# A change to a kernel

A Trainium2 kernel in Tile. Each change is traced through the code before it is run; then its result is given, and at the end why.

## The inputs

From the reference program:

~~~python
D_MODEL = 1024
BATCH = 1
SEQ = 2048
DEPTH = 1
CHUNK = 64
D_MIX = D_MODEL
D_LRU = D_MIX // 2
D_ATTN = D_MIX - D_LRU
HEAD_DIM = 64
N_ATTN_HEADS = D_ATTN // HEAD_DIM
LRU_BLOCKS = 8
LRU_BLOCK_W = D_LRU // LRU_BLOCKS
CONV_W = 4
LRU_C = 8.0
Q_BLOCK = 128
N_IN = 2 * D_LRU + 4 * D_ATTN + N_ATTN_HEADS
DEEPNORM_ALPHA = (2.0 * DEPTH) ** 0.25
DEEPNORM_BETA = (8.0 * DEPTH) ** -0.25
LN_EPS = 1e-5
NEG_INF = -1e30
kernel_name = "hymba_rglru_fox_adaln_deepnorm"
_first_inputs = setup_inputs
_narrow_inputs = setup_inputs
~~~

The reference program's inputs, by name, type and shape:

~~~text
x: float32 [1, 2048, 1024]
c: float32 [1, 1024]
w_ada: float32 [1, 1024, 3072]
b_ada: float32 [1, 3072]
w_in: float32 [1, 1024, 3080]
b_fgate: float32 [1, 8]
conv_w: float32 [1, 4, 512]
conv_b: float32 [1, 512]
w_gate_a: float32 [1, 8, 64, 64]
b_gate_a: float32 [1, 512]
w_gate_x: float32 [1, 8, 64, 64]
b_gate_x: float32 [1, 512]
lru_lambda: float32 [1, 512]
norm_lru: float32 [1, 512]
norm_attn: float32 [1, 512]
w_out: float32 [1, 1024, 1024]
ln_gain: float32 [1, 1024]
ln_bias: float32 [1, 1024]
~~~

## The kernel

This version passes the check below. Parts that the changes do not touch are left out, as marked.

~~~python
import math
from contextlib import ExitStack
import concourse.bass as bass
import concourse.tile as tile
from concourse import mybir
from concourse.bass_isa import ReduceOp
from concourse.masks import make_identity
from concourse._compat import with_exitstack
F16 = mybir.dt.float16
F32 = mybir.dt.float32
F32R = mybir.dt.float32r
AF = mybir.ActivationFunctionType
ALU = mybir.AluOpType
AX = mybir.AxisListType
PSUM = bass.MemoryType.PSUM
DRAM = bass.MemoryType.DRAM
P = 128
S = 2048
D = 1024
C = 512
H = 8
DH = 64
KT = D // P
TT = S // P
NC = 4
CH = 512
EPS = 1e-5
ALPHA = 2.0 ** 0.25
TINY = 1e-30
RS = 2.0 ** 10
LN64 = 6.0 * math.log(2.0)
@with_exitstack
def hybrid_mixer(
# ... lines 34 to 37 left out
    w_ada: bass.AP,
    b_ada: bass.AP,
    w_in: bass.AP,
    b_fgate: bass.AP,
# ... lines 42 to 49 left out
    norm_attn: bass.AP,
    w_out: bass.AP,
    ln_gain: bass.AP,
    ln_bias: bass.AP,
    out: bass.AP,
    dbg=None,
):
# ... lines 57 to 59 left out
    w_ada = w_ada[0]
    w_in = w_in[0]
    w_out = w_out[0]
    con = ctx.enter_context(tc.tile_pool(name="con", bufs=1))
    sb = ctx.enter_context(tc.tile_pool(name="sb", bufs=1))
    dr = ctx.enter_context(tc.tile_pool(name="dr", bufs=1, space=DRAM))
    def cst(shape, name, dt=F32):
        return con.tile(shape, dt, name=name, tag=name)
    def big(shape, dt, name):
        return sb.tile(shape, dt, name=name, tag="S", bufs=5)
    def r4(shape, name, dt=F32):
        return sb.tile(shape, dt, name=name, tag="r4", bufs=7)
    def t2(shape, name, dt=F32):
        return sb.tile(shape, dt, name=name, tag="t2", bufs=10)
    def sm(shape, name, dt=F32):
        return sb.tile(shape, dt, name=name, tag="sm", bufs=32)
    def mm(o, l, r, st, sp, chk=False):
        nc.tensor.matmul(o, lhsT=l, rhs=r, start=st, stop=sp, skip_group_check=chk)
    kd = dr.tile([H, P, S], F16, name="kd", tag="kd")
    kb = dr.tile([H, 68, S], F16, name="kb", tag="kb")
    vd = dr.tile([S, C], F32, name="vd", tag="vd")
    yf = dr.tile([4, P, S], F32, name="yf", tag="yf")
    qd = dr.tile([H, P, S], F16, name="qd", tag="qd")
    zd = dr.tile([S, C], F32, name="zd", tag="zd")
    yd = dr.tile([4, P, 2, S], F16, name="yd", tag="yd")
    wod = dr.tile([KT, P, 2, D], F16, name="wod", tag="wod")
    ident = cst([P, P], "ident")
    make_identity(nc, ident)
    ident16 = cst([P, P], "ident16", F16)
    nc.vector.tensor_copy(ident16, ident)
    identb = cst([P, P], "identb", F16)
    nc.vector.tensor_scalar(identb, ident, 32768.0, None, ALU.mult)
    ones = cst([P, P], "ones")
    nc.vector.memset(ones, 1.0)
    scr = r4([P, P], "scr")
    nc.vector.memset(scr, 0.0)
    nc.gpsimd.affine_select(out=scr, in_=scr, compare_op=ALU.is_ge, fill=-60000.0, base=0,
                            pattern=[[-1, P]], channel_multiplier=1)
    maskn = cst([P, P], "maskn", F16)
    nc.vector.tensor_copy(maskn, scr)
    tri = cst([P, P], "tri")
    nc.gpsimd.affine_select(out=tri, in_=ones, compare_op=ALU.is_ge, fill=0.0, base=0,
                            pattern=[[1, P]], channel_multiplier=-1)
    epsc = cst([P, 1], "epsc")
# ... lines 104 to 106 left out
    NV = 72
    vrow = r4([NV, P], "vrow")
    parts = [(c, 8), (b_ada, 24), (conv_w, 16), (conv_b, 4), (b_gate_a, 4), (b_gate_x, 4),
             (lru_lambda, 4), (norm_lru, 4), (norm_attn, 4)]
    o = 0
    for ap, n in parts:
        flat = ap[0] if len(ap.shape) == 2 else ap[0].rearrange("k n -> (k n)")
        nc.scalar.dma_start(vrow[o:o + n, :], flat.rearrange("(a b) -> a b", b=P))
        o += n
    bfg = cst([P, H], "bfg")
    nc.scalar.dma_start(bfg, b_fgate.partition_broadcast(P) if len(b_fgate.shape) == 1 else b_fgate[0].partition_broadcast(P))
    def all_max(col):
        r = sm([P, 1], "am")
        nc.gpsimd.partition_all_reduce(r, col, channels=P, reduce_op=ReduceOp.max)
        return r
    def absmax_of(src, axis=AX.X):
        col = sm([P, 1], "amc")
        nc.vector.tensor_reduce(out=col, in_=src, axis=axis, op=ALU.max, apply_absolute_value=True)
        r = all_max(col)
        g = sm([P, 1], "amg")
        nc.vector.tensor_scalar(g, r, TINY, None, ALU.max)
        return g
    hT_ctx = ExitStack()
    ps1 = ExitStack()
    pj = ps1.enter_context(tc.tile_pool(name="pj", bufs=4, space=PSUM))
    pg = ps1.enter_context(tc.tile_pool(name="pg", bufs=2, space=PSUM))
    pt = ps1.enter_context(tc.tile_pool(name="pt", bufs=2, space=PSUM))
    vcol = cst([P, NV], "vcol")
    pv = pt.tile([P, CH], F32, name="pv", tag="pt")
# ... lines 136 to 140 left out
    g_col = vcol[:, 64:72]
    cact = cst([P, KT], "cact")
    nc.scalar.activation(cact, c_col, AF.Silu)
    w_ada_v = w_ada.rearrange("(k p) n -> k p n", p=P)
    def ada_acc(col0, name):
        acc = r4([P, D], name)
        for k in range(KT):
            w = r4([P, D], "wada")
            nc.sync.dma_start(w, w_ada_v[k, :, col0:col0 + D])
            if k == 0:
                nc.vector.tensor_scalar(acc, w, cact[:, 0:1], None, ALU.mult)
            else:
                nc.vector.scalar_tensor_tensor(acc, w, cact[:, k:k + 1], acc, ALU.mult, ALU.add)
        return acc
    def ada_cols(acc):
        ps = pt.tile([P, CH], F32, name="pada", tag="pt")
        for m in range(KT):
            mm(ps[:, m:m + 1], acc[:, m * P:(m + 1) * P], ones[:, 0:1], m == 0, m == KT - 1, True)
        return ps
    def ln_stats(halves, eps):
        st = sm([P, 2, 6], "bst")
# ... lines 162 to 164 left out
        nc.vector.bn_aggr(mv, st)
        ve = sm([P, 1], "ve")
        nc.vector.tensor_scalar(ve, mv[:, 1:2], eps, None, ALU.add)
        rs = sm([P, 1], "rs")
        nc.gpsimd.tensor_tensor(out=rs, in0=ve, in1=mhalf[:, 0:1], op=ALU.pow)
        nm = sm([P, 1], "nm")
        nc.vector.scalar_tensor_tensor(nm, mv[:, 0:1], -1.0, rs, ALU.mult, ALU.mult)
        return rs, nm
    def load_x(ci):
        xs = []
        for i in range(4):
            t = ci * 4 + i
            hv = [t2([P, CH], f"xt{g}") for g in range(2)]
            for g in range(2):
                nc.sync.dma_start(hv[g], x[t * P:(t + 1) * P, g * CH:(g + 1) * CH])
            xs.append(hv)
        return xs
    def norm_x(xs):
        for hv in xs:
            rs, nm = ln_stats(hv, EPS)
            for g in range(2):
                nc.gpsimd.tensor_scalar(hv[g], hv[g], rs, nm, ALU.mult, ALU.add)
    a_scale = ada_acc(D, "acc_scale")
    Acol = cst([P, KT], "Acol")
    ps = ada_cols(a_scale)
    nc.vector.scalar_tensor_tensor(Acol, ps[:, 0:KT], 1.0, bada_col[:, 8:16], ALU.add, ALU.add)
    xs = load_x(0)
    norm_x(xs)
    a_shift = ada_acc(0, "acc_shift")
    Bcol = cst([P, KT], "Bcol")
    ps = ada_cols(a_shift)
    nc.vector.tensor_tensor(Bcol, ps[:, 0:KT], bada_col[:, 0:8], ALU.add)
    ma = sm([P, 1], "ma")
    nc.vector.tensor_reduce(out=ma, in_=Acol, axis=AX.X, op=ALU.max, apply_absolute_value=True)
    mb = sm([P, 1], "mb")
    nc.vector.tensor_reduce(out=mb, in_=Bcol, axis=AX.X, op=ALU.max, apply_absolute_value=True)
    bd = sm([P, 1], "bd")
    nc.vector.scalar_tensor_tensor(bd, ma, 32.0, mb, ALU.mult, ALU.add)
    bda = all_max(bd)
    ish = cst([P, 1], "ish")
    nc.vector.tensor_scalar(ish, bda, TINY, 2.0 ** -14, ALU.max, ALU.mult)
    sh = cst([P, 1], "sh")
    nc.vector.reciprocal(sh, ish)
    nc.vector.tensor_scalar(Acol, Acol, sh, None, ALU.mult)
    nc.vector.tensor_scalar(Bcol, Bcol, sh, None, ALU.mult)
    hT = [sb.tile([P, 2, S], F16, name=f"hT{k}", tag="H", bufs=8) for k in range(KT)]
    def make_h(ci, xs):
        sl = slice(ci * CH, (ci + 1) * CH)
        for k in range(KT):
            ps = pt.tile([P, CH], F32, name="ptr", tag="pt")
            ks = slice((k % 4) * P, (k % 4 + 1) * P)
            for i in range(4):
                nc.tensor.transpose(ps[:, i * P:(i + 1) * P], xs[i][k // 4][:, ks], ident)
            hf = sb.tile([P, CH], F32, name="hf", tag="xr", bufs=5)
            nc.scalar.activation(hf, ps, AF.Identity, scale=Acol[:, k:k + 1], bias=Bcol[:, k:k + 1])
            nc.vector.tensor_copy(hT[k][:, 0, sl], hf)
            nc.vector.tensor_tensor(hT[k][:, 1, sl], hf, hT[k][:, 0, sl], ALU.subtract)
    def norm_scalars(am, top, name):
        sc = con.tile([P, 2], F32, name=name, tag=name)
        nc.vector.tensor_scalar(sc[:, 1:2], am, 1.0 / top, None, ALU.mult)
        nc.vector.reciprocal(sc[:, 0:1], sc[:, 1:2])
        return sc
    w_in_v = w_in.rearrange("(k p) n -> p k n", p=P)
    def wh(shape, name):
        return sb.tile(shape, F16, name=name, tag="wh", bufs=6)
    def load_T(col0, name):
        raw = r4([P, KT, P], "wraw")
        nc.sync.dma_start(raw, w_in_v[:, :, col0:col0 + P])
        am = absmax_of(raw, AX.XY)
        sc = norm_scalars(am, RS, f"sc_{name}")
        u = cst([P, 1], f"u_{name}")
        nc.vector.tensor_tensor(u, sc[:, 1:2], ish, ALU.mult)
        w = wh([P, 2, KT, P], "wT")
        nc.scalar.activation(w[:, 0], raw, AF.Copy, scale=sc[:, 0:1])
        nc.vector.scalar_tensor_tensor(w[:, 1], raw, sc[:, 0:1], w[:, 0], ALU.mult, ALU.subtract)
        return w, u
    def load_N(col0, name):
        raws, cols = [], sm([P, 4], "amn")
        for q in range(4):
            raw = r4([P, 2, CH], "wraw")
            nc.sync.dma_start(raw, w_in_v[:, 2 * q:2 * q + 2, col0:col0 + CH])
            nc.vector.tensor_reduce(out=cols[:, q:q + 1], in_=raw, axis=AX.XY, op=ALU.max,
                                    apply_absolute_value=True)
            raws.append(raw)
        am = absmax_of(cols)
        sc = norm_scalars(am, RS, f"sc_{name}")
        u = cst([P, 1], f"u_{name}")
        nc.vector.tensor_tensor(u, sc[:, 1:2], ish, ALU.mult)
        ws = []
        for q in range(4):
            w = wh([P, 2, 2, CH], "wN")
            nc.scalar.activation(w[:, 0], raws[q], AF.Copy, scale=sc[:, 0:1])
            nc.vector.scalar_tensor_tensor(w[:, 1], raws[q], sc[:, 0:1], w[:, 0], ALU.mult, ALU.subtract)
            ws.append(w)
        return ws, u
    def proj_T(w, chunks):
        pss = [pj.tile([P, CH], F32, name="pp", tag="pj") for _ in chunks]
        for k in range(KT):
            for hl in range(2):
                for (ps, ci) in zip(pss, chunks):
                    mm(ps, w[:, 0, k, :], hT[k][:, hl, ci * CH:(ci + 1) * CH], k == 0 and hl == 0, False)
            for (ps, ci) in zip(pss, chunks):
                mm(ps, w[:, 1, k, :], hT[k][:, 0, ci * CH:(ci + 1) * CH], False, k == KT - 1)
        return pss
    def proj_N(ws, tt, extra=None):
        ps = pj.tile([P, CH], F32, name="pn", tag="pj")
        ts = slice(tt * P, (tt + 1) * P)
        for k in range(KT):
            w = ws[k // 2]
            mm(ps, hT[k][:, 0, ts], w[:, 0, k % 2, :], k == 0, False)
            mm(ps, hT[k][:, 0, ts], w[:, 1, k % 2, :], False, False)
            if extra is not None:
                extra(k, 0, tt)
            mm(ps, hT[k][:, 1, ts], w[:, 0, k % 2, :], False, k == KT - 1)
            if extra is not None:
                extra(k, 1, tt)
        return ps
    def log1p_exp(dst, z, n):
        a = t2([P, n], "la")
        nc.vector.scalar_tensor_tensor(a, z, -1.0, z, ALU.mult, ALU.max)
        e = t2([P, n], "le")
        nc.scalar.activation(e, a, AF.Exp, scale=-1.0)
# ... lines 287 to 306 left out
    def load_gates():
        for nm, ap in (("a", w_gate_a), ("x", w_gate_x)):
            raw = t2([P, 4, P], "graw")
            nc.vector.memset(raw, 0.0)
            for e in range(2):
                nc.sync.dma_start(raw[e * DH:(e + 1) * DH, :, e * DH:(e + 1) * DH],
                                  ap[0].rearrange("(j e) a b -> e a j b", e=2)[e])
            hl = r4([P, 2, 4, P], f"gw{nm}", F32R)
            hi, lo = hl[:, 0], hl[:, 1]
            nc.scalar.copy(hi, raw)
            nc.vector.tensor_tensor(lo, raw, hi, ALU.subtract)
            gw[nm] = (hi, lo)
    XL = [big([P, S + 3], F32, f"XL{j}") for j in range(4)]
# ... lines 320 to 322 left out
    def lru_conv(ci, j):
        X = XL[j]
        b0 = ci * CH
        xc = t2([P, CH], "xc")
        nc.scalar.activation(xc, X[:, b0 + 3:b0 + CH + 3], AF.Identity, scale=cwus[j][:, 3:4], bias=cb_col[:, j:j + 1])
        for k in range(3):
            nc.vector.scalar_tensor_tensor(xc, X[:, b0 + k:b0 + k + CH], cwus[j][:, k:k + 1], xc, ALU.mult, ALU.add)
        xh = t2([P, CH], "xh", F32R)
        nc.scalar.copy(xh, xc)
        xl = t2([P, CH], "xl", F32R)
        nc.gpsimd.tensor_tensor(out=xl, in0=xc, in1=xh, op=ALU.subtract)
        return xc, xh, xl
    def lru_gates(ci, j, xc, xh, xl):
        res = []
        for nm, bc in (("a", ba_col), ("x", bx_col)):
            g = pg.tile([P, CH], F32, name="pgate", tag="pg")
# ... lines 339 to 349 left out
        sl = slice(ci * CH, (ci + 1) * CH)
        a = t2([P, CH], "aa")
        nc.scalar.activation(a, r, AF.Exp, scale=L8n[:, j:j + 1])
        nc.scalar.activation(r, r, AF.Tanh, scale=L8p[:, j:j + 1])
# ... lines 354 to 362 left out
    def lru_sumsq(ci):
        sl = slice(ci * CH, (ci + 1) * CH)
        ss = t2([P, CH], "ss")
        nc.gpsimd.tensor_tensor(out=ss, in0=XL[0][:, sl], in1=XL[0][:, sl], op=ALU.mult)
        for j in range(1, 4):
            s2 = t2([P, CH], "s2")
            nc.gpsimd.tensor_tensor(out=s2, in0=XL[j][:, sl], in1=XL[j][:, sl], op=ALU.mult)
            nc.gpsimd.tensor_tensor(out=ss, in0=ss, in1=s2, op=ALU.add)
        return ss
    def lru_norm(ci, ss):
        sl = slice(ci * CH, (ci + 1) * CH)
        ps = pt.tile([P, CH], F32, name="pss", tag="pt")
        mm(ps, ones, ss, True, True)
        rb = t2([P, CH], "rb")
        nc.scalar.activation(rb, ps, AF.Sqrt, scale=1.0 / C, bias=epsc)
        nc.vector.reciprocal(rb, rb)
        for j in range(4):
            nc.vector.tensor_tensor(XL[j][:, sl], XL[j][:, sl], rb, ALU.mult)
    def lru_gen():
        last = None
        for ci in range(NC):
            for jp in range(2):
                js = (2 * jp, 2 * jp + 1)
                cv = [lru_conv(ci, j) for j in js]
                yield
                gt = [lru_gates(ci, j, *cv[e]) for e, j in enumerate(js)]
                for e, j in enumerate(js):
                    lru_back(ci, j, *gt[e])
                if last is not None and jp == 0:
                    lru_norm(*last)
            last = (ci, lru_sumsq(ci))
        yield
        lru_norm(*last)
        yield
    wu = [load_T(j * P, f"xr{j}") for j in range(4)]
    cwus = []
    for j in range(4):
        cwu = cst([P, 4], f"cwu{j}")
        nc.vector.tensor_scalar(cwu, cw_col[:, :, j], wu[j][1], None, ALU.mult)
        cwus.append(cwu)
    def xr_chunk(ci):
        for j in range(4):
            ps = proj_T(wu[j][0], [ci])[0]
            nc.scalar.copy(XL[j][:, 3 + ci * CH:3 + (ci + 1) * CH], ps)
    make_h(0, xs)
    for ci in range(1, NC):
# ... lines 409 to 413 left out
    load_gates()
    crow = t2([2, D], "crow", F16)
    nc.gpsimd.memset(crow, RS)
    for h in range(H):
        for q in range(2):
            nc.gpsimd.dma_start(kb[h, DH:DH + 2, q * D:(q + 1) * D], crow)
    QB = [cst([68, CH], f"qb{i}", F16) for i in range(3)]
    Z = [cst([P, 4, 68], f"Z{i}", F16) for i in range(2)]
    for q in QB:
        nc.gpsimd.dma_start(q[66:68, :], crow[:, 0:CH])
    for z in Z:
        nc.gpsimd.memset(z, 0.0)
    bg = lru_gen()
    k_sc = []
    def qk_group(col0, kind, p, hook=None):
        w, u = load_T(col0 + p * P, f"{kind}{p}")
        st = big([P, S], F32, f"{kind}st")
        for half in range(2):
            pss = proj_T(w, [2 * half, 2 * half + 1])
            for q in range(2):
                ci = 2 * half + q
                nc.scalar.copy(st[:, ci * CH:(ci + 1) * CH], pss[q])
            if hook is not None:
                hook()
        if kind == "k":
            am = absmax_of(st)
            sc = norm_scalars(am, 4.0, f"sck{p}")
            f = cst([P, 1], f"fk{p}")
            nc.vector.tensor_tensor(f, u, sc[:, 1:2], ALU.mult)
            k_sc.append(f)
            s = sc[:, 0:1]
            dsts = [(kd, 1, 0), (kb, None, 0)]
        else:
            s = cst([P, 1], f"fq{p}")
            nc.vector.tensor_tensor(s, u, k_sc[p], ALU.mult)
            dsts = [(qd, 0, 1)]
        for half in range(2):
            hl = wh([P, 2, D], f"{kind}hl")
            sl = slice(half * D, (half + 1) * D)
            nc.scalar.activation(hl[:, 0], st[:, sl], AF.Copy, scale=s)
            nc.vector.scalar_tensor_tensor(hl[:, 1], st[:, sl], s, hl[:, 0], ALU.mult, ALU.subtract)
            for e in range(2):
                es = slice(e * DH, (e + 1) * DH)
                for dst, lo_i, hi_i in dsts:
                    nc.sync.dma_start(dst[2 * p + e, hi_i * DH:(hi_i + 1) * DH, sl], hl[es, 0])
                    if lo_i is not None:
                        nc.sync.dma_start(dst[2 * p + e, lo_i * DH:(lo_i + 1) * DH, sl], hl[es, 1])
    next(bg, None)
    for p in range(4):
        qk_group(3 * C, "k", p, lambda: next(bg, None))
    for _ in bg:
        pass
    a_gate = ada_acc(2 * D, "acc_gate")
    gbc = r4([P, D], "gbc")
    nc.sync.dma_start(gbc, b_ada[0, 2 * D:3 * D].partition_broadcast(P))
    for n in range(2):
        sl = slice(n * CH, (n + 1) * CH)
        ps = pt.tile([P, CH], F32, name="pgt", tag="pt")
        mm(ps, ones, a_gate[:, sl], True, True)
        nc.vector.tensor_tensor(gbc[:, sl], ps, gbc[:, sl], ALU.add)
    w_out_v = w_out.rearrange("(k p) n -> k p n", p=P)
    wocol = sm([P, KT], "wocol")
    for k in range(KT):
        raw = r4([P, D], "woraw")
        nc.sync.dma_start(raw, w_out_v[k])
        nc.vector.tensor_reduce(out=wocol[:, k:k + 1], in_=raw, axis=AX.X, op=ALU.max, apply_absolute_value=True)
    am_w = absmax_of(wocol)
    am_g = absmax_of(g_col)
    am_t = absmax_of(gbc)
    nc.vector.tensor_tensor(am_w, am_w, am_g, ALU.mult)
    nc.vector.tensor_tensor(am_w, am_w, am_t, ALU.mult)
    nc.vector.tensor_scalar(am_w, am_w, TINY, None, ALU.max)
    sc_o = norm_scalars(am_w, RS, "sc_o")
    so = sm([P, 1], "so")
    nc.vector.tensor_scalar(so, sc_o[:, 0:1], 1.0 / ALPHA, None, ALU.mult)
    nc.vector.tensor_scalar(gbc, gbc, so, None, ALU.mult)
    for k in range(KT):
        raw = r4([P, D], "woraw")
        nc.sync.dma_start(raw, w_out_v[k])
        nc.vector.scalar_tensor_tensor(raw, raw, g_col[:, k:k + 1], gbc, ALU.mult, ALU.mult)
        w = wh([P, 2, D], "wo_p")
        nc.scalar.copy(w[:, 0], raw)
        nc.vector.tensor_tensor(w[:, 1], raw, w[:, 0], ALU.subtract)
        nc.sync.dma_start(wod[k], w)
    zcol = cst([P, 32], "zcol")
    for j in range(4):
        w, u = load_T(C + j * P, f"zr{j}")
        for half in range(2):
            pss = proj_T(w, [2 * half, 2 * half + 1])
            for q in range(2):
                ci = 2 * half + q
                sl = slice(ci * CH, (ci + 1) * CH)
                sz = t2([P, CH], "szr")
                nc.scalar.activation(sz, pss[q], AF.Silu, scale=u)
                nc.vector.tensor_reduce(out=zcol[:, 4 * j + ci:4 * j + ci + 1], in_=sz, axis=AX.X, op=ALU.max,
                                        apply_absolute_value=True)
                nc.vector.tensor_tensor(XL[j][:, sl], XL[j][:, sl], sz, ALU.mult)
        nc.sync.dma_start(yf[j], XL[j][:, 0:S])
    raw = t2([P, KT, H], "wfraw")
    nc.sync.dma_start(raw, w_in_v[:, :, 6 * C:6 * C + H])
    am = absmax_of(raw, AX.XY)
    sc_f = norm_scalars(am, RS, "sc_f")
    u_f = cst([P, 1], "u_f")
    nc.vector.tensor_tensor(u_f, sc_f[:, 1:2], ish, ALU.mult)
    wf = cst([P, KT, 2 * H], "wf", F16)
    nc.scalar.activation(wf[:, :, 0:H], raw, AF.Copy, scale=sc_f[:, 0:1])
    nc.vector.scalar_tensor_tensor(wf[:, :, H:2 * H], raw, sc_f[:, 0:1], wf[:, :, 0:H], ALU.mult, ALU.subtract)
    pf = pt.tile([P, TT, 2 * H], F32, name="pf", tag="pt")
    def fl_mm(k, hl, tt):
        ts = slice(tt * P, (tt + 1) * P)
        n = 2 * H if hl == 0 else H
        mm(pf[:, tt, 0:n], hT[k][:, hl, ts], wf[:, k, 0:n], tt == 0 and k == 0 and hl == 0,
           tt == TT - 1 and k == KT - 1 and hl == 1, True)
    wz, uz = load_N(5 * C, "za")
    for tt in range(TT):
        ps = proj_N(wz, tt, fl_mm)
        sz = t2([P, CH], "sza")
        nc.scalar.activation(sz, ps, AF.Silu, scale=uz)
        nc.vector.tensor_reduce(out=zcol[:, 16 + tt:17 + tt], in_=sz, axis=AX.X, op=ALU.max,
                                apply_absolute_value=True)
        nc.sync.dma_start(zd[tt * P:(tt + 1) * P, :], sz)
    am_z = absmax_of(zcol)
    sc_y = norm_scalars(am_z, 2.0 ** 13 / math.sqrt(float(C)), "sc_y")
    kap = cst([P, 1], "kap")
    nc.vector.tensor_tensor(kap, sc_y[:, 1:2], sc_o[:, 1:2], ALU.mult)
    for j in range(4):
        yst = big([P, S], F32, "yst")
        nc.sync.dma_start(yst, yf[j])
        for half in range(2):
            sl = slice(half * D, (half + 1) * D)
            hl = wh([P, 2, D], "yhl")
            nc.scalar.activation(hl[:, 0], yst[:, sl], AF.Copy, scale=sc_y[:, 0:1])
            nc.vector.scalar_tensor_tensor(hl[:, 1], yst[:, sl], sc_y[:, 0:1], hl[:, 0], ALU.mult, ALU.subtract)
            nc.sync.dma_start(yd[j, :, :, sl], hl)
    Wc = cst([P, H, TT], "Wc")
    Tc = cst([P, H, TT], "Tc")
    bias = cst([P, NC, H, TT], "bias")
    ndc = cst([P, NC, H], "ndc")
    ndr = cst([P, 2, P], "ndr", F16)
    def decay_gen():
        fls = t2([P, TT, H], "fls")
        nc.vector.tensor_copy(fls, pf[:, :, 0:H])
        nc.vector.tensor_tensor(fls, fls, pf[:, :, H:2 * H], ALU.add)
        nc.vector.scalar_tensor_tensor(fls, fls, u_f, bfg.unsqueeze(1).broadcast_to([P, TT, H]), ALU.mult, ALU.add)
        lf = t2([P, TT * H], "lf")
        fl2 = fls.rearrange("p t h -> p (t h)")
        log1p_exp(lf, fl2, TT * H)
        lfT = t2([P, H, TT], "lfT")
        nc.vector.scalar_tensor_tensor(lfT, fls.rearrange("p t h -> p h t"), 0.0, lf.rearrange("p (t h) -> p h t", h=H),
                                       ALU.min, ALU.subtract)
        yield
        ps = pt.tile([P, CH], F32, name="pcs", tag="pt")
        lf2 = lfT.rearrange("p h t -> p (h t)")
        mm(ps[:, 0:P], tri, lf2, True, True)
        nc.vector.tensor_copy(Wc, ps[:, 0:P].rearrange("p (h t) -> p h t", t=TT))
        ps = pt.tile([P, CH], F32, name="pct", tag="pt")
        mm(ps[:, 0:P], ones, lf2, True, True)
        nc.vector.tensor_copy(Tc, ps[:, 0:P].rearrange("p (h t) -> p h t", t=TT))
        R = t2([P, NC, H, TT], "R")
        nc.vector.memset(R, 0.0)
        for ci in range(NC):
            top = TT if ci == 0 else 4 * ci + 4
            for kt in range(4 * ci, top - 1):
                nc.vector.tensor_tensor(R[:, ci, :, kt + 1:kt + 2], R[:, ci, :, kt:kt + 1], Tc[:, :, kt:kt + 1], ALU.subtract)
            for kt in range(4 * ci - 1, -1, -1):
                nc.vector.tensor_tensor(R[:, ci, :, kt:kt + 1], R[:, ci, :, kt + 1:kt + 2], Tc[:, :, kt:kt + 1], ALU.add)
            nc.vector.scalar_tensor_tensor(bias[:, ci], R[:, ci], LN64, Wc, ALU.add, ALU.subtract)
        nc.vector.tensor_scalar(ndc, R[:, 0].rearrange("p h (c i) -> p c h i", i=4)[:, :, :, 0], 8.0 / RS, None, ALU.mult)
        nd = t2([P, H, TT], "nd")
        nc.vector.tensor_tensor(nd, R[:, 0], Wc, ALU.subtract)
        yield
        ps = pt.tile([P, CH], F32, name="pnd", tag="pt")
        nc.tensor.transpose(ps[:, 0:P], nd.rearrange("p h t -> p (h t)"), ident)
        ndf = t2([P, P], "ndf")
        nc.vector.tensor_scalar(ndf, ps[:, 0:P], 8.0 / RS, None, ALU.mult)
        nc.vector.tensor_copy(ndr[:, 0], ndf)
        nc.vector.tensor_tensor(ndr[:, 1], ndf, ndr[:, 0], ALU.subtract)
        for h in range(H):
            for a in range(2):
                nc.sync.dma_start(kb[h, DH + 2 + a, :].rearrange("(t p) -> t p", p=P), ndr[h * TT:(h + 1) * TT, a, :])
        yield
    dg = decay_gen()
    next(dg)
    wv, uv = load_N(4 * C, "v")
    vcolm = sm([P, TT], "vcolm")
    for tt in range(TT):
        ps = proj_N(wv, tt)
        dst = t2([P, CH], "vst")
        nc.scalar.copy(dst, ps)
        nc.sync.dma_start(vd[tt * P:(tt + 1) * P, :], dst)
        if tt in (3, 8):
            next(dg)
        nc.vector.tensor_reduce(out=vcolm[:, tt:tt + 1], in_=dst, axis=AX.X, op=ALU.max, apply_absolute_value=True)
    am = absmax_of(vcolm)
    sc_v = norm_scalars(am, RS, "sc_v")
    vs = cst([P, 2], "vs")
    nc.vector.tensor_tensor(vs[:, 0:1], uv, sc_v[:, 1:2], ALU.mult)
    nc.vector.scalar_tensor_tensor(vs[:, 1:2], vs[:, 0:1], 1.0 / C, vs[:, 0:1], ALU.mult, ALU.mult)
    ys = cst([P, 1], "ys")
    nc.vector.tensor_tensor(ys, vs[:, 0:1], sc_y[:, 0:1], ALU.mult)
    V = []
    for g in range(4):
        v = big([P, 4, H, 130], F16, "V16")
        vst = big([P, 4, CH], F32, "vst4")
        nc.sync.dma_start(vst, vd[g * CH:(g + 1) * CH, :].rearrange("(t p) n -> p t n", p=P))
        src = vst.rearrange("p t (h d) -> p t h d", d=DH)
        nc.vector.memset(v[:, :, :, DH:DH + 1], 1.0)
        for t in range(4):
            nc.scalar.activation(v[:, t, :, 0:DH], src[:, t], AF.Copy, scale=sc_v[:, 0:1])
            nc.vector.scalar_tensor_tensor(v[:, t, :, DH + 1:2 * DH + 1], src[:, t], sc_v[:, 0:1],
                                           v[:, t, :, 0:DH], ALU.mult, ALU.subtract)
        V.append(v)
    for p in range(4):
        qk_group(2 * C, "q", p)
    ps1.close()
    ps2 = ctx.enter_context(ExitStack())
    pacc = ps2.enter_context(tc.tile_pool(name="pacc", bufs=3, space=PSUM))
    po = ps2.enter_context(tc.tile_pool(name="po", bufs=1, space=PSUM))
    pm = ps2.enter_context(tc.tile_pool(name="pm", bufs=2, space=PSUM))
    pst = ps2.enter_context(tc.tile_pool(name="pst", bufs=2, space=PSUM))
    lng = r4([P, D], "lng")
    nc.sync.dma_start(lng, ln_gain[0].partition_broadcast(P))
    lnb = r4([P, D], "lnb")
    nc.sync.dma_start(lnb, ln_bias[0].partition_broadcast(P))
    wo = []
    for k in range(KT):
        if k < 6:
            w = wh([P, 2, D], "wo")
        elif k == 6:
            wlast = big([P, 2, 2, D], F16, "wol")
            w = wlast[:, 0]
        else:
            w = wlast[:, 1]
        nc.sync.dma_start(w, wod[k])
        wo.append(w)
    cnt = [0]
    def maxpass(ci, h):
        n = cnt[0]
        cnt[0] += 1
        qb, z = QB[n % 3], Z[n % 2]
        sl = slice(ci * CH, (ci + 1) * CH)
        nk = (ci + 1) * CH
        kk = sb.tile([P, 2, S], F16, name="kk", tag="H", bufs=8)
        nc.sync.dma_start(kk[:, 0, 0:nk], kd[h, :, 0:nk])
        nc.sync.dma_start(kk[0:68, 1, 0:nk], kb[h, :, 0:nk])
        nc.sync.dma_start(qb[0:DH, :], qd[h, DH:P, sl])
        qs = sb.tile([P, CH], F16, name="qs", tag="qs", bufs=3)
        nc.sync.dma_start(qs, qd[h, :, sl])
        nc.gpsimd.memset(qb[DH:DH + 2, :], 0.0)
        mc = sm([P, 4, 4], "mc")
        for i in range(4):
            nk = (4 * ci + i + 1) * P
            for b in range(ci + 1):
                w = min(CH, nk - b * CH)
                ps = pm.tile([P, CH], F32, name="pmx", tag="pm")
                last = b == ci
                mm(ps[:, 0:w], qb[:, i * P:(i + 1) * P], kk[0:68, 1, b * CH:b * CH + w], True, not last)
                if last:
                    mm(ps[:, w - P:w], identb, maskn, False, True)
                nc.vector.tensor_reduce(out=mc[:, i, b:b + 1], in_=ps[:, 0:w], axis=AX.X, op=ALU.max)
        if ci > 0:
            m = sm([P, 4], "mrow")
            nc.vector.tensor_reduce(out=m, in_=mc[:, :, 0:ci + 1], axis=AX.X, op=ALU.max)
        else:
            m = mc[:, :, 0]
        t = sm([P, 4], "trow")
        nc.vector.tensor_scalar(t, m, -1.0 / RS, ndc[:, ci, h:h + 1], ALU.mult, ALU.add)
        nc.vector.tensor_copy(z[:, :, DH], t)
        nc.vector.tensor_tensor(z[:, :, DH + 1], t, z[:, :, DH], ALU.subtract)
        ps = pm.tile([P, CH], F32, name="pzt", tag="pm")
        for i in range(4):
            mm(ps[0:DH + 2, i * P:(i + 1) * P], z[:, i, 0:DH + 2], ident16, i == 0, i == 3, True)
        nc.scalar.copy(qb[DH:DH + 2, :], ps[DH:DH + 2, :])
        return kk, qb, qs
    def s_t(ci, h, kt, kk, qb, qs):
        q0 = max(0, kt - 4 * ci) * P
        w = CH - q0
        ks = slice(kt * P, (kt + 1) * P)
        ps = pst.tile([P, CH], F32, name="pst", tag="pst")
        mm(ps[:, 0:w], kk[:, 0, ks], qs[:, q0:CH], True, False)
        mm(ps[:, 0:w], kk[0:DH + 2, 1, ks], qb[0:DH + 2, q0:CH], False, True)
        pf32 = t2([P, CH], "pf32")
        nc.scalar.activation(pf32[:, 0:w], ps[:, 0:w], AF.Exp, scale=DH ** -0.5, bias=bias[:, ci, h, kt:kt + 1])
        if kt >= 4 * ci:
            nc.gpsimd.affine_select(out=pf32[:, 0:P], in_=pf32[:, 0:P], compare_op=ALU.is_ge, fill=0.0, base=0,
                                    pattern=[[1, P]], channel_multiplier=-1)
        ph = sb.tile([P, 2, CH], F16, name="ph", tag="xr", bufs=5)
# ... lines 701 to 703 left out
    def av(ci, h, kt, ph, acc):
        i0 = max(0, kt - 4 * ci)
        vt = V[kt // 4][:, kt % 4, h, :]
        for i in range(i0, 4):
            o = acc[i // 2][:, (i % 2) * 256:(i % 2) * 256 + 129]
            ms = slice((i - i0) * P, (i - i0 + 1) * P)
            mm(o, ph[:, 0, ms], vt[:, 0:129], kt == 0 and i % 2 == 0, False, True)
            mm(o[:, 0:65], ph[:, 1, ms], vt[:, 0:65], False, kt == 4 * ci + i and i % 2 == 1, True)
    def fin(ci, h, acc, Y):
        for g in range(2):
            a = acc[g].rearrange("p (i n) -> p i n", n=256)
            rv = sm([P, 2, 1], "rv")
            nc.vector.reciprocal(rv, a[:, :, DH:DH + 1])
            tmp = sb.tile([P, 2, DH], F32, name="ytmp", tag="ytmp", bufs=3)
            nc.vector.tensor_copy(tmp, a[:, :, 0:DH])
            nc.vector.tensor_tensor(tmp, tmp, a[:, :, DH + 1:2 * DH + 1], ALU.add)
            nc.vector.tensor_tensor(Y[:, 2 * g:2 * g + 2, h * DH:(h + 1) * DH], tmp, rv.broadcast_to([P, 2, DH]),
                                    ALU.mult)
    def out_gen(ci, Y):
        tail = ci == NC - 1
        yr = sb.tile([P, 4, 2, CH], F16, name="yr", tag="H", bufs=8)
# ... lines 725 to 736 left out
        def prep(i):
# ... lines 738 to 743 left out
            ps = po.tile([P, CH], F32, name="pyt", tag="po")
# ... lines 745 to 752 left out
        for i in range(4):
# ... lines 754 to 758 left out
            for n in range(2):
                ns = slice(n * CH, (n + 1) * CH)
                if tail:
                    pq = pacc.tile([P, CH], F32, name="pout", tag="acc")
                else:
                    pq = po.tile([P, CH], F32, name="pout", tag="po")
# ... lines 765 to 782 left out
    LOOK = 3
    SIDE = 37.0
    Y = {}
# ... lines 786 to 788 left out
    def drain(n):
        while len(pend) > n:
            ci, h, kt, ph, acc = pend.pop(0)
            av(ci, h, kt, ph, acc)
            if kt == 4 * ci + 3:
                fin(ci, h, acc, Y[ci])
                if h == H - 1:
                    side.append(out_gen(ci, Y[ci]))
    def pump(n):
        for _ in range(n):
            while side:
                try:
                    next(side[0])
                    break
                except StopIteration:
                    side.pop(0)
    credit = 0.0
    for n, (ci, h) in enumerate(items):
        kk, qb, qs = nxt
        if n + 1 < len(items):
            nxt = maxpass(*items[n + 1])
        if h == 0:
            Y[ci] = sb.tile([P, 4, CH], F32, name="Y", tag="H", bufs=8)
        acc = [pacc.tile([P, CH], F32, name="acc", tag="acc") for _ in range(2)]
# ... lines 813 to 822 left out
_INS = ["x", "c", "w_ada", "b_ada", "w_in", "b_fgate", "conv_w", "conv_b", "w_gate_a", "b_gate_a",
        "w_gate_x", "b_gate_x", "lru_lambda", "norm_lru", "norm_attn", "w_out", "ln_gain", "ln_bias"]
_OUTS = [((1, 2048, 1024), "float32")]
def kernel(**inputs):
# ... lines 827 to 833 left out
    for name in _INS:
        a = _np.ascontiguousarray(inputs[name])
        arrays[f"in_{name}_dram"] = a
        args.append(nc.dram_tensor(f"in_{name}_dram", a.shape, _mybir.dt.from_np(a.dtype), kind="ExternalInput").ap())
    for i, (shape, dtype) in enumerate(_OUTS):
        dt = _mybir.dt.from_np(_np.dtype(dtype))
        args.append(nc.dram_tensor(f"out_{i}_dram", shape, dt, kind="ExternalOutput").ap())
# ... lines 841 to 845 left out
~~~

## The check

Each version is built for the chip and then run in the instruction-level simulator with its race detector on. The run must end, and the outputs must be finite and agree with the reference within bounds. A version can fail by a data race, a semaphore race, a deadlock, NaN or inf, wrong values, a read of memory that it has not written, or a refusal by the build. The simulator fills memory that was never written with NaN and refuses most reads of bytes that still belong to an earlier tile. Tile gives a tile its slot at its first write; tiles of one tag take their slots in the order in which the code first writes them, while other ready work may be reordered; a deadlock over slots is found when the kernel is built.

## Change 1, to the kernel above

~~~diff
--- before.py
+++ after.py
@@ -66,9 +66,9 @@
     def cst(shape, name, dt=F32):
         return con.tile(shape, dt, name=name, tag=name)
     def big(shape, dt, name):
-        return sb.tile(shape, dt, name=name, tag="S", bufs=5)
+        return sb.tile(shape, dt, name=name, tag="S", bufs=4)
     def r4(shape, name, dt=F32):
-        return sb.tile(shape, dt, name=name, tag="r4", bufs=7)
+        return sb.tile(shape, dt, name=name, tag="r4", bufs=9)
     def t2(shape, name, dt=F32):
         return sb.tile(shape, dt, name=name, tag="t2", bufs=10)
     def sm(shape, name, dt=F32):
@@ -219,8 +219,9 @@
             nc.scalar.activation(hf, ps, AF.Identity, scale=Acol[:, k:k + 1], bias=Bcol[:, k:k + 1])
             nc.vector.tensor_copy(hT[k][:, 0, sl], hf)
             nc.vector.tensor_tensor(hT[k][:, 1, sl], hf, hT[k][:, 0, sl], ALU.subtract)
-    def norm_scalars(am, top, name):
-        sc = con.tile([P, 2], F32, name=name, tag=name)
+    def norm_scalars(am, top, name, sc=None):
+        if sc is None:
+            sc = con.tile([P, 2], F32, name=name, tag=name)
         nc.vector.tensor_scalar(sc[:, 1:2], am, 1.0 / top, None, ALU.mult)
         nc.vector.reciprocal(sc[:, 0:1], sc[:, 1:2])
         return sc
@@ -424,77 +425,125 @@
     for z in Z:
         nc.gpsimd.memset(z, 0.0)
     bg = lru_gen()
+    def split_out(hi, lo, src, sc):
+        nc.scalar.activation(hi, src, AF.Copy, scale=sc)
+        nc.vector.scalar_tensor_tensor(lo, src, sc, hi, ALU.mult, ALU.subtract)
+    def qk_store(dsts, p, hl, sl):
+        for e in range(2):
+            es = slice(e * DH, (e + 1) * DH)
+            for dst, lo_i, hi_i in dsts:
+                nc.sync.dma_start(dst[2 * p + e, hi_i * DH:(hi_i + 1) * DH, sl], hl[es, 0])
+                if lo_i is not None:
+                    nc.sync.dma_start(dst[2 * p + e, lo_i * DH:(lo_i + 1) * DH, sl], hl[es, 1])
     k_sc = []
-    def qk_group(col0, kind, p, hook=None):
-        w, u = load_T(col0 + p * P, f"{kind}{p}")
-        st = big([P, S], F32, f"{kind}st")
+    def k_group(p, hook):
+        w, u = load_T(3 * C + p * P, f"k{p}")
+        sts = [r4([P, 2, CH], "kst") for _ in range(2)]
+        cols = sm([P, 2], "kcol")
         for half in range(2):
             pss = proj_T(w, [2 * half, 2 * half + 1])
             for q in range(2):
-                ci = 2 * half + q
-                nc.scalar.copy(st[:, ci * CH:(ci + 1) * CH], pss[q])
-            if hook is not None:
-                hook()
-        if kind == "k":
-            am = absmax_of(st)
-            sc = norm_scalars(am, 4.0, f"sck{p}")
-            f = cst([P, 1], f"fk{p}")
-            nc.vector.tensor_tensor(f, u, sc[:, 1:2], ALU.mult)
-            k_sc.append(f)
-            s = sc[:, 0:1]
-            dsts = [(kd, 1, 0), (kb, None, 0)]
-        else:
-            s = cst([P, 1], f"fq{p}")
-            nc.vector.tensor_tensor(s, u, k_sc[p], ALU.mult)
-            dsts = [(qd, 0, 1)]
+                nc.scalar.copy(sts[half][:, q, :], pss[q])
+            nc.vector.tensor_reduce(out=cols[:, half:half + 1], in_=sts[half], axis=AX.XY, op=ALU.max,
+                                    apply_absolute_value=True)
+            hook()
+        am = absmax_of(cols)
+        sc = norm_scalars(am, 4.0, f"sck{p}")
+        f = cst([P, 1], f"fk{p}")
+        nc.vector.tensor_tensor(f, u, sc[:, 1:2], ALU.mult)
+        k_sc.append(f)
         for half in range(2):
-            hl = wh([P, 2, D], f"{kind}hl")
-            sl = slice(half * D, (half + 1) * D)
-            nc.scalar.activation(hl[:, 0], st[:, sl], AF.Copy, scale=s)
-            nc.vector.scalar_tensor_tensor(hl[:, 1], st[:, sl], s, hl[:, 0], ALU.mult, ALU.subtract)
-            for e in range(2):
-                es = slice(e * DH, (e + 1) * DH)
-                for dst, lo_i, hi_i in dsts:
-                    nc.sync.dma_start(dst[2 * p + e, hi_i * DH:(hi_i + 1) * DH, sl], hl[es, 0])
-                    if lo_i is not None:
-                        nc.sync.dma_start(dst[2 * p + e, lo_i * DH:(lo_i + 1) * DH, sl], hl[es, 1])
+            hl = wh([P, 2, D], "khl")
+            split_out(hl[:, 0], hl[:, 1], sts[half].rearrange("p a b -> p (a b)"), sc[:, 0:1])
+            qk_store([(kd, 1, 0), (kb, None, 0)], p, hl, slice(half * D, (half + 1) * D))
+    def q_group(p, hook):
+        w, u = load_T(2 * C + p * P, f"q{p}")
+        s = cst([P, 1], f"fq{p}")
+        nc.vector.tensor_tensor(s, u, k_sc[p], ALU.mult)
+        for half in range(2):
+            pss = proj_T(w, [2 * half, 2 * half + 1])
+            hl = wh([P, 2, D], "qhl")
+            for q in range(2):
+                qs = slice(q * CH, (q + 1) * CH)
+                split_out(hl[:, 0, qs], hl[:, 1, qs], pss[q], s)
+            qk_store([(qd, 0, 1)], p, hl, slice(half * D, (half + 1) * D))
+            hook()
+    def wout_gen():
+        a_gate = ada_acc(2 * D, "acc_gate")
+        gbc = r4([P, D], "gbc")
+        nc.sync.dma_start(gbc, b_ada[0, 2 * D:3 * D].partition_broadcast(P))
+        for n in range(2):
+            if n == 0:
+                yield
+            sl = slice(n * CH, (n + 1) * CH)
+            ps = pt.tile([P, CH], F32, name="pgt", tag="pt")
+            mm(ps, ones, a_gate[:, sl], True, True)
+            nc.vector.tensor_tensor(gbc[:, sl], ps, gbc[:, sl], ALU.add)
+        w_out_v = w_out.rearrange("(k p) n -> k p n", p=P)
+        wocol = sm([P, KT], "wocol")
+        for k in range(KT):
+            raw = r4([P, D], "woraw")
+            nc.sync.dma_start(raw, w_out_v[k])
+            nc.vector.tensor_reduce(out=wocol[:, k:k + 1], in_=raw, axis=AX.X, op=ALU.max, apply_absolute_value=True)
+            if k % 2 == 1:
+                yield
+        am_w = absmax_of(wocol)
+        am_g = absmax_of(g_col)
+        am_t = absmax_of(gbc)
+        nc.vector.tensor_tensor(am_w, am_w, am_g, ALU.mult)
+        nc.vector.tensor_tensor(am_w, am_w, am_t, ALU.mult)
+        nc.vector.tensor_scalar(am_w, am_w, TINY, None, ALU.max)
+        norm_scalars(am_w, RS, None, sc_o)
+        so = sm([P, 1], "so")
+        nc.vector.tensor_scalar(so, sc_o[:, 0:1], 1.0 / ALPHA, None, ALU.mult)
+        nc.vector.tensor_scalar(gbc, gbc, so, None, ALU.mult)
+        for k in range(KT):
+            raw = r4([P, D], "woraw")
+            nc.sync.dma_start(raw, w_out_v[k])
+            nc.vector.scalar_tensor_tensor(raw, raw, g_col[:, k:k + 1], gbc, ALU.mult, ALU.mult)
+            w = wh([P, 2, D], "wo_p")
+            nc.scalar.copy(w[:, 0], raw)
+            nc.vector.tensor_tensor(w[:, 1], raw, w[:, 0], ALU.subtract)
+            nc.sync.dma_start(wod[k], w)
+            yield
+    sc_o = cst([P, 2], "sc_o")
     next(bg, None)
     for p in range(4):
-        qk_group(3 * C, "k", p, lambda: next(bg, None))
+        k_group(p, lambda: next(bg, None))
+    wv, uv = load_N(4 * C, "v")
+    vcolm = sm([P, TT], "vcolm")
+    for tt in range(TT):
+        ps = proj_N(wv, tt)
+        dst = t2([P, CH], "vst")
+        nc.scalar.copy(dst, ps)
+        nc.sync.dma_start(vd[tt * P:(tt + 1) * P, :], dst)
+        if tt % 2 == 1:
+            next(bg, None)
+        nc.vector.tensor_reduce(out=vcolm[:, tt:tt + 1], in_=dst, axis=AX.X, op=ALU.max, apply_absolute_value=True)
+    am = absmax_of(vcolm)
+    sc_v = norm_scalars(am, RS, "sc_v")
+    vs = cst([P, 2], "vs")
+    nc.vector.tensor_tensor(vs[:, 0:1], uv, sc_v[:, 1:2], ALU.mult)
+    nc.vector.scalar_tensor_tensor(vs[:, 1:2], vs[:, 0:1], 1.0 / C, vs[:, 0:1], ALU.mult, ALU.mult)
     for _ in bg:
         pass
-    a_gate = ada_acc(2 * D, "acc_gate")
-    gbc = r4([P, D], "gbc")
-    nc.sync.dma_start(gbc, b_ada[0, 2 * D:3 * D].partition_broadcast(P))
-    for n in range(2):
-        sl = slice(n * CH, (n + 1) * CH)
-        ps = pt.tile([P, CH], F32, name="pgt", tag="pt")
-        mm(ps, ones, a_gate[:, sl], True, True)
-        nc.vector.tensor_tensor(gbc[:, sl], ps, gbc[:, sl], ALU.add)
-    w_out_v = w_out.rearrange("(k p) n -> k p n", p=P)
-    wocol = sm([P, KT], "wocol")
-    for k in range(KT):
-        raw = r4([P, D], "woraw")
-        nc.sync.dma_start(raw, w_out_v[k])
-        nc.vector.tensor_reduce(out=wocol[:, k:k + 1], in_=raw, axis=AX.X, op=ALU.max, apply_absolute_value=True)
-    am_w = absmax_of(wocol)
-    am_g = absmax_of(g_col)
-    am_t = absmax_of(gbc)
-    nc.vector.tensor_tensor(am_w, am_w, am_g, ALU.mult)
-    nc.vector.tensor_tensor(am_w, am_w, am_t, ALU.mult)
-    nc.vector.tensor_scalar(am_w, am_w, TINY, None, ALU.max)
-    sc_o = norm_scalars(am_w, RS, "sc_o")
-    so = sm([P, 1], "so")
-    nc.vector.tensor_scalar(so, sc_o[:, 0:1], 1.0 / ALPHA, None, ALU.mult)
-    nc.vector.tensor_scalar(gbc, gbc, so, None, ALU.mult)
-    for k in range(KT):
-        raw = r4([P, D], "woraw")
-        nc.sync.dma_start(raw, w_out_v[k])
-        nc.vector.scalar_tensor_tensor(raw, raw, g_col[:, k:k + 1], gbc, ALU.mult, ALU.mult)
-        w = wh([P, 2, D], "wo_p")
-        nc.scalar.copy(w[:, 0], raw)
-        nc.vector.tensor_tensor(w[:, 1], raw, w[:, 0], ALU.subtract)
-        nc.sync.dma_start(wod[k], w)
+    V = []
+    def v_gen():
+        for g in range(4):
+            v = big([P, 4, H, 130], F16, "V16")
+            nc.vector.memset(v[:, :, :, DH:DH + 1], 1.0)
+            for half in range(2):
+                vst = r4([P, 2, CH], "vst4")
+                r0 = (4 * g + 2 * half) * P
+                nc.sync.dma_start(vst, vd[r0:r0 + 2 * P, :].rearrange("(t p) n -> p t n", p=P))
+                src = vst.rearrange("p t (h d) -> p t h d", d=DH)
+                for t in range(2):
+                    o = v[:, 2 * half + t]
+                    split_out(o[:, :, 0:DH], o[:, :, DH + 1:2 * DH + 1], src[:, t], sc_v[:, 0:1])
+            V.append(v)
+            yield
+    wg = wout_gen()
+    vg = v_gen()
     zcol = cst([P, 32], "zcol")
     for j in range(4):
         w, u = load_T(C + j * P, f"zr{j}")
@@ -508,6 +557,7 @@
                 nc.vector.tensor_reduce(out=zcol[:, 4 * j + ci:4 * j + ci + 1], in_=sz, axis=AX.X, op=ALU.max,
                                         apply_absolute_value=True)
                 nc.vector.tensor_tensor(XL[j][:, sl], XL[j][:, sl], sz, ALU.mult)
+            next(wg, None)
         nc.sync.dma_start(yf[j], XL[j][:, 0:S])
     raw = t2([P, KT, H], "wfraw")
     nc.sync.dma_start(raw, w_in_v[:, :, 6 * C:6 * C + H])
@@ -532,19 +582,30 @@
         nc.vector.tensor_reduce(out=zcol[:, 16 + tt:17 + tt], in_=sz, axis=AX.X, op=ALU.max,
                                 apply_absolute_value=True)
         nc.sync.dma_start(zd[tt * P:(tt + 1) * P, :], sz)
+        if tt % 2 == 1:
+            next(wg, None)
+        if tt % 4 == 3:
+            next(vg, None)
+    for _ in wg:
+        pass
+    for _ in vg:
+        pass
+    def ysplit_gen():
+        for j in range(4):
+            for half in range(2):
+                sl = slice(half * D, (half + 1) * D)
+                yst = r4([P, D], "yst")
+                nc.sync.dma_start(yst, yf[j, :, sl])
+                hl = wh([P, 2, D], "yhl")
+                split_out(hl[:, 0], hl[:, 1], yst, sc_y[:, 0:1])
+                nc.sync.dma_start(yd[j, :, :, sl], hl)
+            yield
     am_z = absmax_of(zcol)
     sc_y = norm_scalars(am_z, 2.0 ** 13 / math.sqrt(float(C)), "sc_y")
     kap = cst([P, 1], "kap")
     nc.vector.tensor_tensor(kap, sc_y[:, 1:2], sc_o[:, 1:2], ALU.mult)
-    for j in range(4):
-        yst = big([P, S], F32, "yst")
-        nc.sync.dma_start(yst, yf[j])
-        for half in range(2):
-            sl = slice(half * D, (half + 1) * D)
-            hl = wh([P, 2, D], "yhl")
-            nc.scalar.activation(hl[:, 0], yst[:, sl], AF.Copy, scale=sc_y[:, 0:1])
-            nc.vector.scalar_tensor_tensor(hl[:, 1], yst[:, sl], sc_y[:, 0:1], hl[:, 0], ALU.mult, ALU.subtract)
-            nc.sync.dma_start(yd[j, :, :, sl], hl)
+    ys = cst([P, 1], "ys")
+    nc.vector.tensor_tensor(ys, vs[:, 0:1], sc_y[:, 0:1], ALU.mult)
     Wc = cst([P, H, TT], "Wc")
     Tc = cst([P, H, TT], "Tc")
     bias = cst([P, NC, H, TT], "bias")
@@ -593,38 +654,12 @@
                 nc.sync.dma_start(kb[h, DH + 2 + a, :].rearrange("(t p) -> t p", p=P), ndr[h * TT:(h + 1) * TT, a, :])
         yield
     dg = decay_gen()
-    next(dg)
-    wv, uv = load_N(4 * C, "v")
-    vcolm = sm([P, TT], "vcolm")
-    for tt in range(TT):
-        ps = proj_N(wv, tt)
-        dst = t2([P, CH], "vst")
-        nc.scalar.copy(dst, ps)
-        nc.sync.dma_start(vd[tt * P:(tt + 1) * P, :], dst)
-        if tt in (3, 8):
-            next(dg)
-        nc.vector.tensor_reduce(out=vcolm[:, tt:tt + 1], in_=dst, axis=AX.X, op=ALU.max, apply_absolute_value=True)
-    am = absmax_of(vcolm)
-    sc_v = norm_scalars(am, RS, "sc_v")
-    vs = cst([P, 2], "vs")
-    nc.vector.tensor_tensor(vs[:, 0:1], uv, sc_v[:, 1:2], ALU.mult)
-    nc.vector.scalar_tensor_tensor(vs[:, 1:2], vs[:, 0:1], 1.0 / C, vs[:, 0:1], ALU.mult, ALU.mult)
-    ys = cst([P, 1], "ys")
-    nc.vector.tensor_tensor(ys, vs[:, 0:1], sc_y[:, 0:1], ALU.mult)
-    V = []
-    for g in range(4):
-        v = big([P, 4, H, 130], F16, "V16")
-        vst = big([P, 4, CH], F32, "vst4")
-        nc.sync.dma_start(vst, vd[g * CH:(g + 1) * CH, :].rearrange("(t p) n -> p t n", p=P))
-        src = vst.rearrange("p t (h d) -> p t h d", d=DH)
-        nc.vector.memset(v[:, :, :, DH:DH + 1], 1.0)
-        for t in range(4):
-            nc.scalar.activation(v[:, t, :, 0:DH], src[:, t], AF.Copy, scale=sc_v[:, 0:1])
-            nc.vector.scalar_tensor_tensor(v[:, t, :, DH + 1:2 * DH + 1], src[:, t], sc_v[:, 0:1],
-                                           v[:, t, :, 0:DH], ALU.mult, ALU.subtract)
-        V.append(v)
+    yg = ysplit_gen()
+    def q_hook():
+        next(dg, None)
+        next(yg, None)
     for p in range(4):
-        qk_group(2 * C, "q", p)
+        q_group(p, q_hook)
     ps1.close()
     ps2 = ctx.enter_context(ExitStack())
     pacc = ps2.enter_context(tc.tile_pool(name="pacc", bufs=3, space=PSUM))
~~~

### Trace

1. The diff, in order.
   - `big`: tag "S" goes from 5 to 4 slots. `r4`: 7 to 9 slots.
   - `norm_scalars` takes an optional `sc` tile.
   - `split_out` and `qk_store` are new helpers.
   - `k_group` stages K in two `r4` tiles "kst" plus an `sm` tile "kcol". `q_group` splits straight from the "pj" PSUM tiles into "qhl".
   - `wout_gen` is the w_out preparation as a generator (r4, wh, sm, pt). `sc_o` becomes an early constant.
   - The V projection moves up, between the K groups and the z groups. `v_gen` fills V16 (tag S), staging through `r4`.
   - Hooks `next(wg)` and `next(vg)` enter the zr and za loops, and both generators are drained afterwards.
   - `ysplit_gen` stages yf through `r4`. `q_hook` drives `dg` and `yg`.
   - The old blocks are removed. Nothing after `ps1.close()` is altered.

2. Space. The largest S tile is V16: 4*8*130*2 = 8320 B. XL is 2051*4 = 8204 B. An r4 slot is 4096 B. The change is -8320 + 8192 = -128 B before padding. "sc_o" stays one constant [P, 2] tile. Space does not grow.

3. `norm_scalars(am_w, RS, None, sc_o)`: does it write before `kap` reads? It writes `sc_o[:, 1:2]`, then `[:, 0:1]`. `kap` reads `sc_o[:, 1:2]` after `for _ in wg: pass`. The writer is traced first, under the same name. Closed.

4. K path. The halves are [P, 2, CH], 4096 B each. The reductions fill cols 0 and 1 before `absmax_of(cols)`. `sts[half].rearrange("p a b -> p (a b)")` is contiguous, 1024 wide, and matches `hl[:, 0]`. r4 holders here are 2 gate tiles, 2 kst and 1 wraw, with the next group's tiles following: below 9. wh holders are 1 wT and 2 khl, of 6. Closed.

5. `bg` inside the V loop. `lru_gen` yields 8 + 2 = 10 times. One call comes before the groups and eight from the hooks, so call 9 ends after `lru_sumsq(3)`. At tt=1, call 10 runs the last `lru_norm`; at tt=3 the generator ends. At tt=1 "vst" is held across that call while one `rb` is taken and `ss` is live, out of ten t2 slots. "pss" takes one of two pt slots, and pf is not yet written. Closed.

6. Generator counts. `wout_gen` yields 1 + 4 + 8 = 13 times. The zr loop gives 8 calls. Call 2 does both "pgt" matmuls and k=0,1; call 5 ends with k=7; call 6 makes the scales and k=0 of the second pass. So pgt lies before pf in tag pt. The za loop gives 8 more calls, enough to finish. wh holds four "wN" while wo_p rotates in the other two. r4 holds gbc, four wraw for a time, woraw and vst4, within nine. Closed.

7. `v_gen`. Call g comes at tt=3, 7, 11, 15. The four V16 tiles need the four XL slots. XL[j]'s last reader is `nc.sync.dma_start(yf[j], XL[j][:, 0:S])`, in the zr loop before the za loop, and it waits for nothing later. The lru generator is exhausted. So V[0..3] get the slots. Rows: g=0, half=1 gives r0=256, to 512; g=3, half=1 gives 1792 to 2048. Columns 0:64, the one at 64, and 65:129 are written, and `av` reads 0:129. No NaN. After this all four S slots belong to V.

8. q path. `split_out` reads a PSUM fp32 tile on ScalarE and then on VectorE with `hi` from SBUF: one PSUM input, which the Trainium skill's PSUM page permits. Do the two engines collide on that bank? The VectorE instruction reads `hi`, which ScalarE writes, so it waits on it. The next chunk is another pj bank. Closed.

9. `dg` and `yg`. The hook runs 8 times. `dg` finishes its kb writes on call 3 and `yg` its four j on call 4, so both end before `ps1.close()`. fls and lfT stay in t2 across two calls with no other heavy t2 user in `q_group`. yd, kb and qd are written before maxpass or out_gen is traced. `next(dg, None)` tolerates the end. Closed.

10. S users after `ps1.close()`. The unchanged lines read `elif k == 6: wlast = big([P, 2, 2, D], F16, "wol")` and `nc.sync.dma_start(w, wod[k])`. `wlast` has tag S. Before the change: V[0..3] plus wol = 5 slots, exactly `bufs=5`. Now: 4 V tiles plus wol = 5 tiles for 4 slots. Can a V tile be released before wol is needed?

11. V lifetimes. `vt = V[kt // 4][:, kt % 4, h, :]` is read for kt = 0..4*ci+3. `tail = ci == NC - 1` marks ci=3 as the last block. With ci=3, kt runs 0..15, so every V tile is read by the last head, h=7. The earliest release is that of V[0], after kt=3 of (3,7). wol's first write, the DMA of wod[6], must wait for that.

12. Does that item depend on wol? After (0,7), `side.append(out_gen(0, Y[0]))` places the projection of block 0. It needs all KT weights, two of them halves of wlast; the exact matmul lines are left out, but `wo` has no other purpose. Its result goes to `po.tile(... name="pout", tag="po")`, and po has one slot. An output group cannot finish without wo[6] and wo[7], so the single po slot stays held, and the next `pyt` or `pout` cannot be first written. Could the scheduler simply run ci=1..3 ahead of it?

13. Stalled output work keeps slots. `yr` and `Y` of blocks 0, 1 and 2 are in tag H with 8 slots: up to six held, seven with Y[3], while each item needs a kk and the next item's kk is requested before its own work ends. First writes of a tag keep code order, so any temporary that out_gen draws after a pout from sm or t2 stands ahead of the later items' "pf32", "mrow" or "rv". Those lines are omitted, so which tag blocks first is not settled. The shape is a cycle all the same: wol waits for V's last reader, that reader is reached only through tiles queued behind out_gen's, and out_gen waits for wol.

14. Other outcomes. wol could not take V's bytes early, since the slot needs a release, so no stale read arises. Steps 3 to 9 leave no race, NaN or range error. The only fault met is the fifth S tile. Removing the old "kst", "yst" and "vst4" from S makes four look enough, but "wol" stayed. The forecast is a slot deadlock, found at the build; the residual doubt is that unseen out_gen tags might allow full deferral.

Verdict before the run: it deadlocks (chance of passing: 4 in 100).

### Result

The version deadlocked.

~~~text
DeadlockException: Deadlock detected!
Tile wol_5316 (needed by I-5317, InstDMACopy from kernel.py::682) is waiting for a slot of tag 'S' of pool 'sb' (bufs=4); all of that tag's slots are held by V16_3948, V16_4156, V16_4357, V16_4551.
Tile xres_9351 (needed by I-9352, InstDMACopy from kernel.py::777) is waiting for a slot of tag 'r4' of pool 'sb' (bufs=9); all of that tag's slots are held by lnb_5302, lng_5300, xres_6345, xres_6375, xres_6785, xres_7196, xres_8178, xres_8224, xres_8787.
Tile pout_6594 (needed by I-6595, InstMatmult from kernel.py::77) is waiting for a slot of tag 'po' of pool 'po' (bufs=1); all of that tag's slots are held by pout_6467.
Tile qs_7078 (needed by I-7079, InstDMACopy from kernel.py::696) is waiting for a slot of tag 'qs' (without tag= or offset=, a tile's tag is its name) of pool 'sb' (bufs=3); all of that tag's slots are held by qs_6407, qs_6622, qs_6864.
Tile kk_7525 (needed by I-7526, InstDMACopy from kernel.py::692) is waiting for a slot of tag 'H' of pool 'sb' (bufs=8); all of that tag's slots are held by Y_5387, Y_6224, kk_6403, kk_6618, kk_6860, kk_7074, kk_7310, yr_6291.
Tile pst_6837 (needed by I-6838, InstMatmult from kernel.py::77) is waiting for a slot of tag 'pst' (without tag= or offset=, a tile's tag is its name) of pool 'pst' (bufs=2); all of that tag's slots are held by pst_6796, pst_6813.
Tile pmx_6875 (needed by I-6876, InstMatmult from kernel.py::77) is waiting for a slot of tag 'pm' of pool 'pm' (bufs=2); all of that tag's slots are held by pmx_6868, pmx_6871.
If the tiles on a line above must be live at the same time, raise bufs= for their tag or give some of them another tag.
  line 876, in kernel: with _tile.TileContext(nc) as tc:
~~~

## Trying a fix

Steps 10 to 13 found this. The message's first line is their fifth S tile: wol_5316 waits while V16_3948, V16_4156, V16_4357 and V16_4551 hold `bufs=4`. pout_6594, waiting for pout_6467, is step 13's stalled output; the kk, qs and xres lines show its backlog.

~~~diff
--- before.py
+++ after.py
@@ -675,9 +675,6 @@
         if k < 6:
             w = wh([P, 2, D], "wo")
-        elif k == 6:
-            wlast = big([P, 2, 2, D], F16, "wol")
-            w = wlast[:, 0]
         else:
-            w = wlast[:, 1]
+            w = r4([P, 2, D], "wol", F16)
         nc.sync.dma_start(w, wod[k])
         wo.append(w)
~~~

Tag S then keeps only the four V16 tiles. Each `wol` is 2 * 1024 * 2 = 4096 B, exactly an r4 slot, so space does not grow. With lng and lnb the two hold four of nine r4 slots, leaving five for xres, as seven slots did before the change. Left-out lines likely use the weights only through `wo`. A value fault or race hidden by the build failure is the remaining risk; steps 3 to 9 make it small. Chance of passing: 90 in 100.

The patched version passed the check.

The run confirms that nine r4 slots carry lng, lnb, both `wol` tiles and the xres tiles; the patched version was not run on a chip. Four S slots now suffice, so the fault is cured and the change is kept. The two r4 slots that the change added are given up to weights. Restoring `bufs=5` in `big` would be another way, at 8320 B more; whether that fits was not tried. The forecast's remark on `wo` guessed at left-out lines, as it said.

## Why change 1 failed

The rule, from the message, is that a tile waits until a slot of its tag is released. A slot whose tile is read until the last block therefore cannot serve a tile that the first block's output work needs, where the last block can only be reached once that output work has released its own slots. Before the change, `bufs=5` in `big` gave V four slots and the weights the fifth. That the held "po" slot waits on those weights remains likely, since its matmul lines are left out.

On a chip. The build stops while the instructions are being ordered, so no program exists and nothing reaches a chip.

The trace in hindsight. The forecast was right. Steps 10 and 11 decided it. Step 9 is false in "fls and lfT stay in t2 across two calls": the last read of fls is the lfT instruction, before the first yield, and only lfT reaches the second call. Steps 12 and 13 rested on left-out lines of out_gen. The message settles the doubt on full deferral: the output work's tiles block in "r4" and "po", and "H" is full as well. The patched version passed, so no second fault was hidden from the check.

To carry over. When a change lowers `bufs` of a shared tag because some users moved away, list every remaining user, in unchanged lines too, and count those that live together. Here four V16 tiles stay to the last block, so wol needs a fifth slot or another tag.
